# A change to a kernel

A Trainium2 kernel in raw Bass. Each change is traced through the code before it is run; then its result is given, and at the end why.

## The inputs

From the reference program:

~~~python
D_MODEL = 1024
BATCH = 1
SEQ = 1024
DEPTH = 1
N_MIXERS = 2
N_MEM = 256
MIX_WIDTH = 3 * D_MODEL // 4
MEM_HEADS = 4
MEM_HEAD_DIM = D_MODEL // 16
MEM_WIDTH = MEM_HEADS * MEM_HEAD_DIM
CHUNK = 64
GLA_HEADS = 4
GLA_KEY_WIDTH = D_MODEL // 2
GLA_DK = GLA_KEY_WIDTH // GLA_HEADS
GLA_DV = MIX_WIDTH // GLA_HEADS
GLA_GATE_RANK = 16
GLA_GATE_NORMALIZER = 16.0
GLA_IN_WIDTH = 2 * GLA_KEY_WIDTH + 2 * MIX_WIDTH + GLA_GATE_RANK + MEM_WIDTH
HG_EXPAND = 128
HG_HEADS = MIX_WIDTH // HG_EXPAND
HG_DK = HG_EXPAND
HG_DV = MIX_WIDTH // HG_HEADS
HG_IN_WIDTH = 4 * MIX_WIDTH + MEM_WIDTH
N_GROUPS = 4
EXPERTS_PER_GROUP = 4
N_EXPERTS = N_GROUPS * EXPERTS_PER_GROUP
EXPERT_FF = 256
TOP_K_IN_GROUP = 2
NORM_EPS = 1e-6
kernel_name = 'hybrid_gla_hgrn2_memxattn_hmoe'
_drawn_inputs = setup_inputs
def setup_inputs(seed: int = 0) -> dict:
    key = jax.random.key(seed)
    ks = jax.random.split(key, 24)
    n_gla = (DEPTH + N_MIXERS - 1) // N_MIXERS
    n_hg = DEPTH // N_MIXERS
    def nrm(k, shape, scale):
        return jax.random.normal(k, shape, jnp.float32) * scale
    def gain(k, shape):
        return 1.0 + 0.02 * jax.random.normal(k, shape, jnp.float32)
    return {
        'x': nrm(ks[0], (BATCH, SEQ, D_MODEL), 1.0),
        'mem': nrm(ks[1], (BATCH, N_MEM, D_MODEL), 1.0),
        'mix_norm': gain(ks[2], (DEPTH, D_MODEL)),
        'ffn_norm': gain(ks[3], (DEPTH, D_MODEL)),
        'mem_norm': gain(ks[4], (DEPTH, D_MODEL)),
        'final_norm': gain(ks[5], (D_MODEL,)),
        'gla_w_in': nrm(ks[6], (n_gla, D_MODEL, GLA_IN_WIDTH), D_MODEL ** -0.5),
        'gla_w_gate_up': nrm(ks[7], (n_gla, GLA_GATE_RANK, GLA_KEY_WIDTH), GLA_GATE_RANK ** -0.5),
        'gla_b_gate': nrm(ks[8], (n_gla, GLA_KEY_WIDTH), 0.1),
        'gla_out_norm': gain(ks[9], (n_gla, GLA_DV)),
        'hg_w_in': nrm(ks[10], (n_hg, D_MODEL, HG_IN_WIDTH), D_MODEL ** -0.5),
        'hg_lower_bounds': nrm(ks[11], (DEPTH, MIX_WIDTH), 0.1),
        'hg_out_norm': gain(ks[12], (n_hg, HG_DV)),
        'w_mem_kv': nrm(ks[13], (DEPTH, D_MODEL, 2 * MEM_WIDTH), D_MODEL ** -0.5),
        'w_out': nrm(ks[14], (DEPTH, MIX_WIDTH + MEM_WIDTH, D_MODEL), (MIX_WIDTH + MEM_WIDTH) ** -0.5),
        'w_group': nrm(ks[15], (DEPTH, D_MODEL, N_GROUPS), D_MODEL ** -0.5),
        'b_group': nrm(ks[16], (DEPTH, N_GROUPS), 0.01),
        'w_router': nrm(ks[17], (DEPTH, D_MODEL, N_EXPERTS), D_MODEL ** -0.5),
        'b_router': nrm(ks[18], (DEPTH, N_EXPERTS), 0.01),
        'w_up': nrm(ks[19], (DEPTH, N_EXPERTS, D_MODEL, 2 * EXPERT_FF), D_MODEL ** -0.5),
        'w_down': nrm(ks[20], (DEPTH, N_EXPERTS, EXPERT_FF, D_MODEL), EXPERT_FF ** -0.5),
    }
def setup_inputs(seed=0):
    import zlib
    import numpy as np
    out = dict(_drawn_inputs(seed))
    spreads = {}
    factors = {'mem_norm': 8.0,
     'final_norm': 7.313,
     'gla_out_norm': 16.558,
     'b_group': 36.59,
     'b_router': 51.831,
     'ffn_norm': 7.44,
     'gla_b_gate': 2.939}
    for name, (base, spread) in spreads.items():
        noise = np.random.default_rng([zlib.crc32(name.encode()), seed]).standard_normal(out[name].shape)
        drawn = base * np.exp(spread * noise) if base else spread * noise
        out[name] = __import__('jax').numpy.asarray(drawn.astype(out[name].dtype))
    for name, factor in factors.items():
        out[name] = (out[name] * factor).astype(out[name].dtype)
    return out
~~~

## The kernel

This version passes the check below. Parts that the changes do not touch are left out, as marked.

~~~python
from contextlib import ExitStack
import concourse.bass as bass
from concourse import mybir
P = 128
class Chain:
    def __init__(self, eng, sem):
        self.eng, self.sem, self.base, self.n, self.turn, self.per = eng, sem, 0, 0, 0, 0
    def link(self, ins):
        ins.then_inc(self.sem, 1)
        self.n += 1
        self.eng.wait_ge(self.sem, self.turn * self.per + (self.base + self.n))
    def enter(self, turn, per):
        self.turn, self.per = turn, per
    def leave(self, turns):
        assert self.n - self.start == self.per, (self.n - self.start, self.per)
        self.base += self.per * (turns - 1)
        self.turn = 0
    def mark(self):
        self.start = self.n
def hybrid_layer(nc, x, mem, mix_norm, ffn_norm, mem_norm, final_norm, gla_w_in, gla_w_gate_up,
# ... lines 21 to 26 left out
    T, D = x.shape[1], x.shape[2]
    N_MEM = mem.shape[1]
    TILES, KD = T // P, D // P
    HEADS = 4
    KEY = gla_w_gate_up.shape[2]
    RANK = gla_w_gate_up.shape[1]
    DV = gla_out_norm.shape[1]
    MIX = HEADS * DV
# ... lines 35 to 39 left out
    GROUPS = w_group.shape[2]
    EXPERTS = w_router.shape[2]
    PER = EXPERTS // GROUPS
    FF = w_down.shape[2]
    KF = FF // P
# ... lines 45 to 48 left out
    LEVELS = 7
    CHOICES = 2
    BLOCKS = (T * CHOICES + EXPERTS * (P - 1)) // P
# ... lines 52 to 61 left out
    with ExitStack() as ctx:
        def sb(name, shape, dt=f32):
            return ctx.enter_context(nc.sbuf_tensor(name, shape, dt))
        def sem(name):
            return ctx.enter_context(nc.semaphore(name))
        def sems(name, n):
            return [sem(f"{name}{i}") for i in range(n)]
# ... lines 69 to 71 left out
        mqT = sb("mqT", [P, 2, T])
        fac = sb("fac", [P, 3, 512])
# ... lines 74 to 76 left out
        k_decayed = sb("k_decayed", [P, HEADS, P])
        k_decayedT = sb("k_decayedT", [P, HEADS, P])
        mq_tile = sb("mq_tile", [P, 2, P])
        state = sb("state", [P, HEADS, DV])
        mix = sb("mix", [P, HEADS, DV])
        gate = sb("gate", [P, HEADS, DV])
        out_gain = sb("out_gain", [P, 1, DV])
        mem_kT = sb("mem_kT", [P, 2, N_MEM])
        mem_v = sb("mem_v", [P, MTILES, MEMW])
# ... lines 86 to 93 stand in the diff
        eps = sb("eps", [P, 4])
        spare = sb("spare", [P, 2])
        sumsq, meansq, rstd = stat[:, 0:2], stat[:, 2:4], stat[:, 4:6]
        neg_max, row_sum, row_inv = stat[:, 8:12], stat[:, 12:16], stat[:, 16:20]
# ... lines 98 to 100 left out
        xT = region_a[:, :].rearrange("p (k t) -> p k t", k=KD)
        qT = acts[:, 0:4096].rearrange("p (h t) -> p h t", h=HEADS)
        kT = acts[:, 4096:8192].rearrange("p (h t) -> p h t", h=HEADS)
# ... lines 104 to 116 left out
        h_tile, u_tile = region_a[:, 0:1024], region_a[:, 1024:2048]
        uT = region_a[:, 2048:3072].rearrange("p (k t) -> p k t", k=KD)
# ... lines 119 to 123 left out
        psum = [ctx.enter_context(nc.psum_tensor(f"bank{b}", [P, 512], f32)) for b in range(8)]
        def heads_of(bank):
            return psum[bank][:, :].rearrange("p (h t) -> p h t", h=HEADS)
        def cols(bank, n, parts):
            return psum[bank][:, 0:n].rearrange("p (a b) -> p a b", a=parts)
        small_loaded, gains_loaded = sem("small_loaded"), sem("gains_loaded")
        out_gain_loaded, ffn_gain_loaded = sem("out_gain_loaded"), sem("ffn_gain_loaded")
        pool_step, dve_step = sem("pool_step"), sem("dve_step")
        ident_built, half_built, state_zero = sem("ident_built"), sem("half_built"), sem("state_zero")
        masks_built = sem("masks_built")
# ... lines 134 to 140 left out
        filled, drained = sems("bank_filled", 8), sems("bank_drained", 8)
        arg_ready, exp_ready, fac_used = sem("arg_ready"), sem("exp_ready"), sems("fac_used", 3)
        kd_ready, mq_ready, decay_ready = sem("kd_ready"), sem("mq_ready"), sem("decay_ready")
        negmax_ready, probs_ready = sem("negmax_ready"), sem("probs_ready")
        tanh_ready, o_sq_ready, o_sumsq_ready = sem("tanh_ready"), sem("o_sq_ready"), sem("o_sumsq_ready")
# ... lines 146 to 151 stand in the diff
        w_loaded, y_stored, gathered = sems("w_loaded", 3), sems("y_stored", 3), sems("gathered", 3)
        idx_ready = sem("idx_ready")
        rows_filled, rowsT_low, rowsT_high = sem("rows_filled"), sem("rowsT_low"), sem("rowsT_high")
        up_filled, silu_ready, hid_ready = sem("up_filled"), sem("silu_ready"), sem("hid_ready")
        hidT_filled, hidT_ready, down_filled = sem("hidT_filled"), sem("hidT_ready"), sem("down_filled")
        y_low, y_high = sem("y_low"), sem("y_high")
        final_gain_loaded = sem("final_gain_loaded")
        ya_loaded, yb_loaded, h_loaded = sems("ya_loaded", 2), sems("yb_loaded", 2), sems("h_loaded", 2)
        slot_copied = sem("slot_copied")
        sum_ready, f_sumsq, f_rstd = sem("sum_ready"), sem("f_sumsq"), sem("f_rstd")
        out_ready, out_stored = sem("out_ready"), sems("out_stored", 2)
# ... lines 163 to 165 left out
        JOBS = ([(0, "mem_k", g, 0) for g in range(2)] + [(0, "mem_v", m, 0) for m in range(MTILES)]
                + [(1, "rank", 0, s) for s in range(2)] + [(1, "mem_q", g, s) for g in range(2) for s in range(2)]
                + [(2, "k", h, s) for h in range(HEADS) for s in range(2)]
                + [(3, "q", h, s) for h in range(HEADS) for s in range(2)]
                + [(4 + n, "vg", n, t) for n in range(3) for t in range(TILES)])
        GATES_BEFORE = next(n for n, j in enumerate(JOBS) if j[1] == "q")
        GATE_JOBS = [(h, s) for h in range(HEADS) for s in range(2)]
# ... lines 173 to 179 stand in the diff
            for d in dims:
                n *= d
            v = rt[:, at:at + n]
            if len(dims) == 2:
                return v.rearrange("p (a b) -> p a b", a=dims[0])
            if len(dims) == 3:
                return v.rearrange("p (a b c) -> p a b c", a=dims[0], b=dims[1])
            return v
# ... lines 188 to 205 left out
        G, E, TG, TE = GROUPS, EXPERTS, TILES * GROUPS, TILES * EXPERTS
# ... lines 207 to 216 left out
        extra, extra_upto, code_low, code_high = small(1408, E), small(1424, E), small(1440, E), small(1456, E)
        slot_f, row_f, block_f = small(1488, 2, TILES), small(1504, 2, TILES), small(1520, 2, TILES)
        token_id = small(1536, TILES)
        weight = small(1552, 2, TILES)
        upto_cmp = small(1600, EXTRA, E)
        block_iota, row_iota = small(1856, BLOCKS), small(1920, P)
        tri = small(2048, P)
        ones = small(2176, P)
# ... lines 225 to 230 stand in the diff
        expert_table = ints[:, 128:128 + BLOCKS]
        iota_i = ints[:, 256:256 + P]
        idx_tile = ints[:, 400:403]
# ... lines 234 to 254 left out
        def at_tile(t):
            return slice(t * P, t * P + P) if isinstance(t, int) else ds(t * P, P)
        def one_tile(t):
            return slice(t, t + 1) if isinstance(t, int) else ds(t, 1)
        def hold(eng, sem, value):
            if not (isinstance(value, int) and value <= 0):
                eng.wait_ge(sem, value)
        block = ctx.enter_context(nc.Block())
        @block.sync
        def _(sp):
            sp.dma_start(mix_gain, mix_norm[0:1, :].partition_broadcast(P).rearrange("p a n -> p (a n)")).then_inc(gains_loaded, 16)
            sp.dma_start(mem_gain, mem_norm[0:1, :].partition_broadcast(P).rearrange("p a n -> p (a n)")).then_inc(gains_loaded, 16)
# ... lines 267 to 282 left out
            sp.dma_start(ffn_gain, ffn_norm[0:1, :].partition_broadcast(P).rearrange("p a n -> p (a n)")).then_inc(ffn_gain_loaded, 16)
            with sp.Fori(0, TILES) as t:
                sp.wait_ge(h_stored, t * 16)
                sp.wait_ge(u_ready, t)
# ... lines 287 to 289 left out
                sp.wait_ge(u_ready, t + 1)
                sp.dma_start(u_dram[ds(t * P, P), :], u_tile).then_inc(u_stored, 16)
# ... lines 292 to 314 left out
            sp.dma_start(final_gain, final_norm.rearrange("(a n) -> a n", a=1).partition_broadcast(P).rearrange("p a n -> p (a n)")).then_inc(final_gain_loaded, 16)
# ... lines 316 to 325 left out
        def _(pool):
            c = Chain(pool, pool_step)
            pool.dma_start(b_gate[:, :], gla_b_gate[0].rearrange("(h p) -> p h", p=P), allow_slow_non_contiguous=True).then_inc(small_loaded, 16)
            pool.dma_start(w_gate, gla_w_gate_up[0]).then_inc(small_loaded, 16)
# ... lines 330 to 337 stand in the diff
            pool.memset(eps[:, :], EPS)
            pool.memset(minus_half[:, :], -0.5).then_inc(half_built, 1)
            c.link(pool.memset(ident[:, :], 0.0))
            pool.affine_select(out=ident[:, :], in_=ident[:, :], compare_op=ALU.not_equal, fill=1.0, base=0,
                               pattern=[[-1, P]], channel_multiplier=1).then_inc(ident_built, 1)
            pool.wait_ge(half_built, 1)
            def wait_apart(*waits):
                for s, v in waits:
                    pool.wait_ge(s, v)
                pool.tensor_tensor(spare[:, 0:1], minus_half[:, 0:1], minus_half[:, 0:1], ALU.mult)
# ... lines 348 to 367 left out
            def exponent(t, f):
                bt = bT[:, :, at_tile(t)]
                hold(pool, fac_used[f % 3], t * 3 + f // 3)
                if f == 0:
                    f0 = fac[:, 0, :].rearrange("p (h t) -> p h t", h=HEADS)
                    pool.tensor_tensor(f0, bt[:, :, P - 1:P].to_broadcast([P, HEADS, P]), bt, ALU.subtract).then_inc(arg_ready, 1)
                    return
                s = (P // 2) >> (f - 2)
                fh = fac[:, f % 3, :].rearrange("p (h b a s) -> p h b a s", h=HEADS, a=2, s=s)
                bh = bt.rearrange("p h (b a s) -> p h b a s", a=2, s=s)
# ... lines 378 to 391 stand in the diff
                    for f in range(4, LEVELS + 2):
                        exponent(t, f)
                    g_t = vg[:, one_tile(t), MIX:2 * MIX].rearrange("p a (h d) -> p (a h) d", h=HEADS)
                    wait_apart((tanh_ready, t + 1))
                    c.link(pool.tensor_tensor(gate[:, :, :], gate[:, :, :], g_t, ALU.mult))
# ... lines 397 to 411 stand in the diff
            pool.wait_ge(h_stored, 16 * TILES)
            c.link(pool.memset(ones, 1.0))
            c.link(pool.affine_select(out=tri, in_=ones, compare_op=ALU.is_gt, fill=0.0, base=0,
# ... lines 415 to 418 left out
            c.link(pool.tensor_scalar(expert_base, iota_i[:, 0:E], float(P), None, ALU.mult))
# ... lines 420 to 456 left out
        def _(act):
# ... lines 458 to 460 left out
            def evac_low(i, u, dst):
                act.wait_ge(x_transposed[u], i + 1)
                act.activation(dst, cols(2 * u, 512, 4), ACT.Copy).then_inc(xT_low[u], 1)
# ... lines 464 to 472 left out
            act.wait_ge(small_loaded, 16 * 6)
            for n, job in enumerate(JOBS):
                if n == GATES_BEFORE:
                    for m, (h, s) in enumerate(GATE_JOBS):
# ... lines 477 to 480 left out
                        act.activation(log_term[u], psum[2 + u][:, :], ACT.Abs, bias=b_gate[:, h:h + 1]).then_inc(gate_log[u], 1)
# ... lines 482 to 493 left out
            def factor(t, f):
                if f == 1:
                    hold(act, fac_used[1], t * 3)
                    act.activation(fac[:, 1, :].rearrange("p (h t) -> p h t", h=HEADS), bT[:, :, at_tile(t)], ACT.Exp,
                                   scale=GATE_SCALE).then_inc(exp_ready, 1)
# ... lines 499 to 515 stand in the diff
                    hold(act, drained[5], t * 3)
                    act.activation(decay_all.unsqueeze(2), bT[:, :, at_tile(t)][:, :, P - 1:P], ACT.Exp, scale=GATE_SCALE).then_inc(decay_ready, 1)
                    factor(t, 4)
                    act.wait_ge(negmax_ready, t + 1)
                    hold(act, probs_ready, t)
                    hold(act, filled[5], t * 3)
                    for n in range(MHEADS):
                        ins = act.activation(probs[:, n, :], cols(4 + n // 2, 512, 2)[:, n % 2, :], ACT.Exp,
                                             bias=neg_max[:, n:n + 1], scale=M_SCALE, accum_out=row_sum[:, n:n + 1])
                        if n % 2:
                            ins.then_inc(drained[4 + n // 2], 1)
                    factor(t, 5)
                if s is not None:
                    act.wait_ge(filled[7], s * 3 + 1)
                    hold(act, filled[3], s * 3)
                    act.activation(catT[:, 0:4, :], heads_of(7), ACT.Copy).then_inc(drained[7], 1)
                if t is not None:
                    for f in range(6, LEVELS + 2):
                        factor(t, f)
                    g_t = vg[:, one_tile(t), MIX:2 * MIX].rearrange("p a (h d) -> p (a h) d", h=HEADS)
                    hold(act, mix_ready, t)
                    act.activation(gate[:, :, :], g_t, ACT.Tanh, scale=0.5).then_inc(tanh_ready, 1)
# ... lines 538 to 553 stand in the diff
            act.wait_ge(exp_arg, 2)
            act.activation(w_sec, w_sec, ACT.Exp).then_inc(exp_done, 1)
            def evac_rows(j, u):
                act.wait_ge(rows_filled, j + 1)
                act.activation(rowsT[:, u, 0:4, :], heads_of(0), ACT.Copy).then_inc(rowsT_low, 1)
            def gate_and_y(j, i, u):
                act.wait_ge(up_filled, j + 1)
                act.activation(silu[:, u, :], psum[2][:, 0:FF], ACT.Silu).then_inc(silu_ready, 1)
            def evac_y(j, i, u):
                act.wait_ge(down_filled, j + 1)
                act.wait_ge(y_stored[u], i * 16)
                act.activation(y_rows[:, u, 0:512], psum[4][:, :], ACT.Copy).then_inc(y_low, 1)
# ... lines 566 to 580 left out
        def _(dve):
            c = Chain(dve, dve_step)
            def wait_apart(*waits):
                for s, v in waits:
                    hold(dve, s, v)
                dve.memset(spare[:, 1:2], 0.0)
# ... lines 587 to 597 left out
            def norm_tile(i, u, gain):
# ... lines 599 to 601 left out
                dve.scalar_tensor_tensor(x_norm[:, u, :], x_in[:, u, :], rstd[:, u:u + 1], gain, ALU.mult, ALU.mult).then_inc(norm_ready[u], 1)
            def evac_high(i, u, dst):
                dve.wait_ge(x_transposed[u], i + 1)
                dve.tensor_copy(dst, cols(2 * u + 1, 512, 4)).then_inc(xT_high[u], 1)
# ... lines 606 to 614 left out
            dve.wait_ge(small_loaded, 16 * 6)
            for n, job in enumerate(JOBS):
                if n == GATES_BEFORE:
                    for m, (h, s) in enumerate(GATE_JOBS):
# ... lines 619 to 622 left out
                        dve.tensor_scalar(min_term[u], psum[2 + u][:, :], b_gate[:, h:h + 1], 0.0, ALU.add, ALU.min).then_inc(gate_min[u], 1)
                        dve.wait_ge(gate_min[u], m // 2 + 1)
                        dve.wait_ge(gate_log[u], m // 2 * 3 + 3)
                        for q in range(4):
                            part = slice(q * P, (q + 1) * P)
                            ins = dve.tensor_tensor_scan(bT[:, h, s * 512 + q * P:s * 512 + (q + 1) * P], min_term[u][:, part],
                                                         log_term[u][:, part], 0.0, ALU.add, ALU.subtract)
                        ins.then_inc(gate_summed[u], 1)
                if n % 2 == 1:
                    dve.wait_ge(job_filled[n % 4], n // 4 + 1)
                    dst, src, scale = job_result(job, n)
                    dve.tensor_scalar(dst, src, scale, None, ALU.mult).then_inc(job_drained[n % 4], 1)
            dve.wait_ge(state_zero, 1)
            for b in (0, 2):
# ... lines 637 to 647 stand in the diff
                qh = qT[:, :, at_tile(t)].rearrange("p h (b a s) -> p h b a s", a=2, s=s)
# ... lines 649 to 674 stand in the diff
                                                       cols(4 + h // 2, 2 * DV, 2)[:, h % 2, :], ALU.mult, ALU.add)
                        if h % 2:
                            ins.then_inc(drained[4 + h // 2], 1)
                    dve.wait_ge(o_sq_ready, s + 1)
# ... lines 679 to 685 stand in the diff
                    dve.wait_ge(o_rstd_ready, s + 1)
                    hold(dve, filled[3], s * 3)
                    for b in (3, 2):
                        dve.tensor_tensor(mix[:, 2 * (b - 2):2 * (b - 1), :], cols(b, 2 * DV, 2),
                                          o_rstd[:, 2 * (b - 2):2 * (b - 1)].unsqueeze(2).to_broadcast([P, 2, DV]), ALU.mult).then_inc(drained[b], 1)
                if t is not None:
                    hold(dve, drained[5], t * 3)
# ... lines 693 to 695 left out
                    dve.tensor_scalar(neg_max, neg_max, M_SCALE, None, ALU.mult).then_inc(negmax_ready, 1)
                    keep(t, 0)
                    level(t, 2)
                if s is not None:
                    dve.wait_ge(filled[3], s * 3 + 2)
                    dve.tensor_copy(catT[:, 4:6, :], cols(3, 2 * P, 2)).then_inc(drained[3], 1)
                if t is not None:
# ... lines 703 to 705 left out
                    level(t, 4)
# ... lines 707 to 709 left out
                    dve.tensor_tensor(probs[:, :, :], probs[:, :, :], row_inv.unsqueeze(2).to_broadcast([P, MHEADS, N_MEM]), ALU.mult).then_inc(probs_ready, 1)
                    keep(t, 3)
                    level(t, 5)
# ... lines 713 to 719 stand in the diff
                    dve.tensor_copy(probsT[:, 0:2, :, :].rearrange("p h m t -> p (h m) t"), heads_of(4)).then_inc(drained[4], 1)
                    keep(t, 6)
                    keep(t, 7)
# ... lines 723 to 754 stand in the diff
                c.link(dve.tensor_tensor(equal, values, best.unsqueeze(2).to_broadcast(wide), ALU.is_equal))
                c.link(dve.tensor_copy(seen, equal[:, :, 0]))
                c.link(dve.tensor_copy(hot[:, :, 0], equal[:, :, 0]))
# ... lines 758 to 782 left out
            dve.tensor_tensor(member, a_te, b_te, ALU.add).then_inc(member_ready, 1)
# ... lines 784 to 818 left out
            for n in range(2 * TILES):
# ... lines 820 to 824 left out
                dve.tensor_scalar(block_hot[u], block_iota, block_f[:, choice, t:t + 1], token_id[:, t:t + 1],
                                  ALU.is_equal, ALU.mult).then_inc(hot_ready, 1)
            dve.wait_ge(table_filled, 1)
            dve.tensor_copy(token_table, psum[2][:, 0:BLOCKS]).then_inc(tables_ready, 1)
            def evac_rows(j, u):
                dve.wait_ge(rows_filled, j + 1)
                dve.tensor_copy(rowsT[:, u, 4:8, :], heads_of(1)).then_inc(rowsT_high, 1)
            def moe_dve(j, i, u, last=False):
                dve.wait_ge(silu_ready, j + 1)
                dve.tensor_tensor(hid[:, u, :], psum[2][:, FF:2 * FF], silu[:, u, :], ALU.mult).then_inc(hid_ready, 1)
# ... lines 835 to 837 left out
                dve.tensor_copy(hidT[:, u, :, :], cols(3, KF * P, KF)).then_inc(hidT_ready, 1)
                dve.wait_ge(down_filled, j + 1)
                dve.wait_ge(y_stored[u], i * 16)
                dve.tensor_copy(y_rows[:, u, 512:1024], psum[5][:, :]).then_inc(y_high, 1)
# ... lines 842 to 847 left out
            with dve.Fori(0, TILES // 2) as i:
                for u in range(2):
# ... lines 850 to 852 left out
                    dve.scalar_tensor_tensor(h_in[:, u, :], y_a[:, u, :], weight[:, 0, ds(t, 1)], h_in[:, u, :], ALU.mult, ALU.add).then_inc(sum_ready, 1)
                    dve.wait_ge(sum_ready, i * 4 + (2 * u + 1))
                    dve.wait_ge(yb_loaded[u], i * 16 + 16)
                    dve.scalar_tensor_tensor(h_in[:, u, :], y_b[:, u, :], weight[:, 1, ds(t, 1)], h_in[:, u, :], ALU.mult, ALU.add).then_inc(sum_ready, 1)
                for u in range(2):
# ... lines 858 to 860 left out
                    dve.scalar_tensor_tensor(o_out[:, u, :], h_in[:, u, :], rstd[:, u:u + 1], final_gain, ALU.mult, ALU.mult).then_inc(out_ready, 1)
        @block.tensor
        def _(pe):
            pe.wait_ge(ident_built, 1)
            def turn(dst, src, inc=None):
                ins = pe.transpose(dst, src, ident[:, :])
                if inc is not None:
                    ins.then_inc(inc, 1)
# ... lines 869 to 884 left out
            for n, (c, kind, g, s) in enumerate(JOBS):
                if n == GATES_BEFORE:
                    pe.wait_ge(small_loaded, 16 * 6)
# ... lines 888 to 904 left out
                for k in range(KD):
# ... lines 906 to 917 left out
                    ins = pe.matmul(o, a, b, start=(k == 0), stop=(k == KD - 1))
                ins.then_inc(job_filled[n % 4], 1)
# ... lines 920 to 926 left out
            def use(bank, tile, k):
                hold(pe, drained[bank], tile * USES[bank] + k)
            def out_projection(s):
# ... lines 930 to 933 left out
                for b in (2, 3):
                    for k in range(KD):
                        ins = pe.matmul(psum[b][:, :], catT[:, k, :], w_out_half[b - 2][:, k, :], start=(k == 0), stop=(k == KD - 1))
                        if k == KD - 1:
                            ins.then_inc(filled[b], 1)
                        yield
            def mix_pe(t, s):
                mix_flat = mix[:, :, :].rearrange("p h d -> p (h d)")
                if t is not None:
                    v_t = vg[:, one_tile(t), 0:MIX].rearrange("p a (h d) -> p (a h) d", h=HEADS)
                    pe.wait_ge(fac_used[0], t * 3 + 1)
# ... lines 945 to 947 left out
                    pe.wait_ge(mq_ready, t + 1)
                    for b in (4, 5):
                        use(b, t, 0)
                        part = slice((b - 4) * MHD, (b - 3) * MHD)
                        for e in range(2):
                            ins = pe.matmul(cols(b, 512, 2)[:, e, :], mq_tile[part, e, :], mem_kT[part, e, :], start=True, stop=True)
                        ins.then_inc(filled[b], 1)
# ... lines 955 to 979 left out
                if t is not None:
                    pe.wait_ge(drained[4], t * 3 + 2)
                    pe.wait_ge(drained[5], t * 3 + 2)
                    use(6, t, 1)
                    for place in range(MHEADS):
                        h = 2 * (place % 2) + place // 2
                        o = psum[6][(h % 2) * MHD:(h % 2 + 1) * MHD, (h // 2) * P:(h // 2 + 1) * P]
# ... lines 987 to 1008 stand in the diff
                        use(b, t, 0)
                        for e in range(2):
                            h = 2 * (b - 2) + e
                            o = cols(b, 2 * DV, 2)[:, e, :]
                            pe.matmul(o, scoresT[:, h, :], v_t[:, h, :], start=True, stop=False)
# ... lines 1014 to 1023 stand in the diff
                if lvl < LEVELS:
                    f = lvl + 2
# ... lines 1026 to 1032 stand in the diff
                ins.then_inc(filled[b], 1)
            mix_pe(0, None)
# ... lines 1035 to 1040 stand in the diff
            flat = member.rearrange("p t e -> p (t e)")
            pe.matmul(psum[0][:, 0:TE], tri, flat, start=True, stop=True)
            pe.matmul(psum[1][:, 0:TE], ones, flat, start=True, stop=True).then_inc(rank_filled, 1)
            for n in range(2 * TILES):
                pe.wait_ge(hot_ready, n + 1)
                ins = pe.matmul(psum[2][:, 0:BLOCKS], row_hot[n % 2], block_hot[n % 2], start=(n == 0), stop=(n == 2 * TILES - 1))
                ins.then_inc(hot_used if n < 2 * TILES - 1 else table_filled, 1)
# ... lines 1048 to 1054 left out
            def moe_pe(j, i, u, last=False):
# ... lines 1056 to 1059 left out
                for k in range(KD):
                    ins = pe.matmul(psum[2][:, 0:2 * FF], rowsT[:, u, k, :], up_w[u][:, k, :], start=(k == 0), stop=(k == KD - 1))
                ins.then_inc(up_filled, 1)
# ... lines 1063 to 1071 left out
                for n in range(2):
                    for k in range(KF):
                        ins = pe.matmul(psum[4 + n][:, :], hidT[:, u, k, :], down_w[u][:, k, n * 512:(n + 1) * 512], start=(k == 0), stop=(k == KF - 1))
                ins.then_inc(down_filled, 1)
# ... lines 1076 to 1099 left out
~~~

## The check

Each version is built for the chip and then run in the instruction-level simulator with its race detector on. The run must end, and the outputs must be finite and agree with the reference within bounds. A version can fail by a data race, a semaphore race, a deadlock, NaN or inf, wrong values, a read of memory that it has not written, or a refusal by the build. The simulator fills memory that was never written with NaN and refuses most reads of bytes that still belong to an earlier tile.

## Change 1, to the kernel above

~~~diff
--- before.py
+++ after.py
@@ -86,8 +86,8 @@
         masks = sb("masks", [P, LEVELS + 1, P], u8)
         ident = sb("ident", [P, P])
         w_route = sb("w_route", [P, KD, GROUPS + EXPERTS])
-        b_route = sb("b_route", [P, GROUPS + EXPERTS])
-        logits = sb("logits", [P, TILES, GROUPS + EXPERTS])
+        b_route = sb("b_route", [GROUPS + EXPERTS, 1])
+        logitsT = sb("logitsT", [GROUPS + EXPERTS, T])
         b_gate = sb("b_gate", [P, HEADS])
         stat = sb("stat", [P, 48])
         minus_half = sb("minus_half", [P, 4])
@@ -146,6 +146,7 @@
         o_rstd_ready, mix_ready = sem("o_rstd_ready"), sem("mix_ready")
         x_tile_loaded, h_sumsq_ready, h_rstd_ready = sem("x_tile_loaded"), sem("h_sumsq_ready"), sem("h_rstd_ready")
         u_ready, h_stored, u_stored = sem("u_ready"), sem("h_stored"), sem("u_stored")
+        logits_filled = sem("logits_filled")
         exp_arg, exp_done, ones_built = sem("exp_arg"), sem("exp_done"), sem("ones_built")
         member_ready, rank_filled, hot_ready = sem("member_ready"), sem("rank_filled"), sem("hot_ready")
         hot_used, table_filled, tables_ready = sem("hot_used"), sem("table_filled"), sem("tables_ready")
@@ -173,7 +174,13 @@
         def last_job(chunk):
             return max(n for n, j in enumerate(JOBS) if j[0] == chunk)
         w_out_half = [ring[:, 1, :, :], ring[:, 0, :, :]]
-        USES = [4, 4, 3, 3, 3, 3, 2, 3]
+        USES = [4, 5, 2, 3, 3, 3, 2, 3]
+        def scores_at(t, lvl):
+            if lvl % 2 == 0:
+                return t * 4 + lvl // 2
+            return lvl // 2 if isinstance(t, int) and t == 0 else t * 5 + (lvl // 2 - 1)
+        def rowsT_at(t, s):
+            return s * 5 + (4 if t is None else 8)
         rt = region_a
         def small(at, *dims):
             n = 1
@@ -225,6 +232,7 @@
         expert_f = small(2304, BLOCKS)
         one_minus = small(2368, E)
         expert_base = small(2384, E)
+        logits = small(4224, TILES, G + E)
         ints = rt[:, 2560:3200].bitcast(i32)
         slot_i, row_i, block_i = ints[:, 0:16], ints[:, 16:32], ints[:, 32:48]
         token_table = ints[:, 64:64 + BLOCKS]
@@ -330,8 +338,8 @@
             pool.dma_start(out_gain[:, :, :], gla_out_norm[0:1, :].partition_broadcast(P)).then_inc(out_gain_loaded, 16)
             pool.dma_start(w_route[:, :, 0:G], w_group[0].rearrange("(k p) n -> p k n", p=P), allow_slow_non_contiguous=True).then_inc(small_loaded, 16)
             pool.dma_start(w_route[:, :, G:G + E], w_router[0].rearrange("(k p) n -> p k n", p=P), allow_slow_non_contiguous=True).then_inc(small_loaded, 16)
-            pool.dma_start(b_route[:, 0:G], b_group[0:1, :].partition_broadcast(P).rearrange("p a n -> p (a n)")).then_inc(small_loaded, 16)
-            pool.dma_start(b_route[:, G:G + E], b_router[0:1, :].partition_broadcast(P).rearrange("p a n -> p (a n)")).then_inc(small_loaded, 16)
+            pool.dma_start(b_route[0:G, :], b_group.rearrange("a n -> n a"), allow_slow_non_contiguous=True).then_inc(small_loaded, 16)
+            pool.dma_start(b_route[G:G + E, :], b_router.rearrange("a n -> n a"), allow_slow_non_contiguous=True).then_inc(small_loaded, 16)
             mask_rows = acts[:, 16384:16384 + 3 * P].bitcast(i32)
             pool.iota(mask_rows[:, 0:P], [[1, P]], base=0, channel_multiplier=0)
             pool.iota(mask_rows[:, P:2 * P], [[0, P]], base=0, channel_multiplier=1).then_inc(masks_built, 1)
@@ -378,14 +386,11 @@
                 mid = bh[:, :, :, 1, 0:1].to_broadcast([P, HEADS, P // (2 * s), s])
                 pool.tensor_tensor(fh[:, :, :, 0, :], mid, bh[:, :, :, 0, :], ALU.subtract)
                 pool.tensor_tensor(fh[:, :, :, 1, :], bh[:, :, :, 1, :], mid, ALU.subtract).then_inc(arg_ready, 1)
-            def mix_pool(t, s):
-                if t is not None:
-                    for f in (0, 2, 3):
-                        exponent(t, f)
+            def mix_pool(t, s, ahead=True):
                 if s is not None:
                     pool.wait_ge(o_sumsq_ready, s + 1)
                     rms(o_rstd, o_meansq, o_sumsq, 4).then_inc(o_rstd_ready, 1)
-                    pool.wait_ge(drained[2], s * 3 + 1)
+                    pool.wait_ge(drained[2], s * 2 + 1)
                     pool.wait_ge(drained[3], s * 3 + 1)
                     pool.tensor_tensor(mix[:, :, :], mix[:, :, :], gate[:, :, :], ALU.mult).then_inc(mix_ready, 1)
                 if t is not None:
@@ -397,15 +402,21 @@
                     wait_apart()
                     c.link(pool.tensor_tensor(gate[:, :, :], gate[:, :, :], g_t, ALU.add))
                     c.link(pool.tensor_tensor(gate[:, :, :], gate[:, :, :], out_gain[:, :, :].to_broadcast([P, HEADS, DV]), ALU.mult))
+                if t is not None and ahead:
+                    for f in (0, 2, 3):
+                        exponent(t + 1, f)
                 if s is not None:
                     pool.wait_ge(h_sumsq_ready, s + 1)
                     rms(h_rstd, h_meansq, h_sumsq, 1).then_inc(h_rstd_ready, 1)
+            for f in (0, 2, 3):
+                exponent(0, f)
             mix_pool(0, None)
-            with pool.Fori(1, TILES) as t:
+            with pool.Fori(1, TILES - 1) as t:
                 c.enter(t - 1, 5)
                 c.mark()
                 mix_pool(t, t - 1)
-            c.leave(TILES - 1)
+            c.leave(TILES - 2)
+            mix_pool(TILES - 1, TILES - 2, ahead=False)
             mix_pool(None, TILES - 1)
             pool.wait_ge(drained[7], TILES * USES[7])
             pool.wait_ge(u_stored, 16 * TILES)
@@ -499,17 +510,15 @@
                 else:
                     act.wait_ge(arg_ready, t * 8 + max(f, 1))
                     act.activation(fac[:, f % 3, :], fac[:, f % 3, :], ACT.Exp, scale=GATE_SCALE).then_inc(exp_ready, 1)
-            def mix_act(t, s):
-                if t is not None:
-                    for f in range(4):
-                        factor(t, f)
+            def mix_act(t, s, ahead=True):
                 if s is not None:
                     hold(act, o_sumsq_ready, s)
                     for b in (3, 2):
-                        act.wait_ge(filled[b], s * 3 + 1)
+                        act.wait_ge(filled[b], s * USES[b] + 1)
                         ins = act.activation(o_sq[:, 2 * (b - 2):2 * (b - 1), :], cols(b, 2 * DV, 2), ACT.Square, scale=DV ** -0.5)
                     ins.then_inc(o_sq_ready, 1)
                 if t is not None:
+                    factor(t, 1)
                     act.wait_ge(filled[6], t * 2 + 1)
                     hold(act, filled[5], t * 3)
                     act.activation(k_decayedT[:, :, :], heads_of(6), ACT.Copy).then_inc(drained[6], 1)
@@ -538,16 +547,22 @@
                     act.wait_ge(filled[5], t * 3 + 2)
                     hold(act, filled[6], t * 2)
                     act.activation(probsT[:, 2:4, :, :].rearrange("p h m t -> p (h m) t"), heads_of(5), ACT.Copy).then_inc(drained[5], 1)
-                if s is not None:
-                    act.wait_ge(drained[2], s * 3 + 2)
+                    if ahead:
+                        for f in (0, 2, 3):
+                            factor(t + 1, f)
+                if s is not None:
+                    act.wait_ge(drained[2], s * 2 + 2)
                     act.wait_ge(drained[3], s * 3 + 3)
                     hold(act, u_stored, s * 16)
                     act.activation(u_tile, h_tile, ACT.Square, scale=D ** -0.5, accum_out=h_sumsq).then_inc(h_sumsq_ready, 1)
                     act.wait_ge(filled[7], s * 3 + 2)
                     act.activation(uT[:, 0:4, :], heads_of(7), ACT.Copy).then_inc(drained[7], 1)
+            for f in (0, 2, 3):
+                factor(0, f)
             mix_act(0, None)
-            with act.Fori(1, TILES) as t:
+            with act.Fori(1, TILES - 1) as t:
                 mix_act(t, t - 1)
+            mix_act(TILES - 1, TILES - 2, ahead=False)
             mix_act(None, TILES - 1)
             act.wait_ge(exp_arg, 1)
             act.activation(g_exp, g_exp, ACT.Exp).then_inc(exp_done, 1)
@@ -637,11 +652,11 @@
                 dve.wait_ge(job_drained[b], len(range(b, len(JOBS), 4)))
             dve.wait_ge(ffn_gain_loaded, 16)
             def heads_done(t):
-                return 0 if isinstance(t, int) and t == 0 else (t - 1) * 3 + 1
+                return 0 if isinstance(t, int) and t == 0 else (t - 1) * 2 + 1
             def level(t, lvl):
                 f, s = lvl + 2, (P // 2) >> lvl
-                dve.wait_ge(exp_ready, t * 9 + (f + 1))
-                hold(dve, filled[lvl % 2], t * 4 + lvl // 2)
+                dve.wait_ge(exp_ready, t * 9 + (f + 1 if f > 3 else f))
+                hold(dve, filled[lvl % 2], scores_at(t, lvl))
                 fh = fac[:, f % 3, :].rearrange("p (h b a s) -> p h b a s", h=HEADS, a=2, s=s)
                 oh = qk[:, lvl % 2, :, :].rearrange("p h (b a s) -> p h b a s", a=2, s=s)
                 kh = kT[:, :, at_tile(t)].rearrange("p h (b a s) -> p h b a s", a=2, s=s)
@@ -649,26 +664,27 @@
                 dve.tensor_tensor(oh[:, :, :, 0, :], kh[:, :, :, 0, :], fh[:, :, :, 0, :], ALU.mult)
                 dve.tensor_tensor(oh[:, :, :, 1, :], qh[:, :, :, 1, :], fh[:, :, :, 1, :], ALU.mult).then_inc(fac_used[f % 3], 1)
             def keep(t, lvl):
-                before = (filled[2], heads_done(t)) if lvl == 0 else (drained[(lvl - 1) % 2], t * 4 + ((lvl - 1) // 2 + 1))
-                wait_apart((filled[lvl % 2], t * 4 + (lvl // 2 + 1)), before)
+                before = (filled[2], heads_done(t)) if lvl == 0 else (drained[(lvl - 1) % 2], scores_at(t, lvl - 1) + 1)
+                wait_apart((filled[lvl % 2], scores_at(t, lvl) + 1), before)
                 mask = masks[:, lvl:lvl + 1, :].to_broadcast([P, HEADS, P])
                 dve.copy_predicated(scoresT[:, :, :], mask, heads_of(lvl % 2)).then_inc(drained[lvl % 2], 1)
-            def mix_dve(t, s):
-                fac_heads = [fac[:, f, :].rearrange("p (h t) -> p h t", h=HEADS) for f in range(2)]
+            fac_heads = [fac[:, f, :].rearrange("p (h t) -> p h t", h=HEADS) for f in range(2)]
+            def start_tile(t):
+                dve.wait_ge(exp_ready, t * 9 + 1)
+                hold(dve, filled[6], t * 2)
+                dve.tensor_tensor(k_decayed[:, :, :], kT[:, :, at_tile(t)], fac_heads[0], ALU.mult).then_inc(fac_used[0], 1)
+                hold(dve, filled[5], t * 3 - 1 if not isinstance(t, int) else max(t * 3 - 1, 0))
+                dve.tensor_scalar(mq_tile[:, :, :], mqT[:, :, at_tile(t)], 1.0, None, ALU.mult).then_inc(mq_ready, 1)
+                level(t, 0)
+                level(t, 1)
+            def mix_dve(t, s, ahead=True):
                 if t is not None:
                     kt, qt = kT[:, :, at_tile(t)], qT[:, :, at_tile(t)]
-                    dve.wait_ge(exp_ready, t * 9 + 1)
-                    hold(dve, filled[6], t * 2)
-                    dve.tensor_tensor(k_decayed[:, :, :], kt, fac_heads[0], ALU.mult).then_inc(fac_used[0], 1)
-                    hold(dve, filled[5], t * 3)
-                    dve.tensor_scalar(mq_tile[:, :, :], mqT[:, :, at_tile(t)], 1.0, None, ALU.mult).then_inc(mq_ready, 1)
-                    level(t, 0)
-                    level(t, 1)
                 if s is not None:
                     for b in (4, 5):
                         dve.wait_ge(filled[b], s * 3 + 3)
                     for b in (2, 3):
-                        dve.wait_ge(filled[b], s * 3 + 1)
+                        dve.wait_ge(filled[b], s * USES[b] + 1)
                     dve.wait_ge(decay_ready, s + 1)
                     for h in range(HEADS):
                         ins = dve.scalar_tensor_tensor(state[:, h, :], state[:, h, :], decay_all[:, h:h + 1],
@@ -679,7 +695,7 @@
                     hold(dve, o_rstd_ready, s)
                     dve.tensor_reduce(o_sumsq, o_sq[:, :, :], AX.X, ALU.add).then_inc(o_sumsq_ready, 1)
                 if t is not None:
-                    dve.wait_ge(exp_ready, t * 9 + 2)
+                    dve.wait_ge(exp_ready, t * 9 + 4)
                     hold(dve, filled[2], heads_done(t))
                     dve.tensor_tensor(q_decayed[:, :, :], qt, fac_heads[1], ALU.mult).then_inc(fac_used[1], 1)
                 if s is not None:
@@ -713,7 +729,7 @@
                     keep(t, 4)
                     level(t, 6)
                     keep(t, 5)
-                    dve.wait_ge(filled[1], t * 4 + 3)
+                    dve.wait_ge(filled[1], scores_at(t, 5) + 1)
                     dve.tensor_scalar(qk[:, 1, :, :], kt, 1.0, None, ALU.mult).then_inc(kd_ready, 1)
                     dve.wait_ge(filled[4], t * 3 + 2)
                     hold(dve, filled[6], t * 2)
@@ -723,32 +739,37 @@
                 if s is not None:
                     dve.wait_ge(x_tile_loaded, s * 16 + 16)
                     for b in (2, 3):
-                        dve.wait_ge(filled[b], s * 3 + b)
+                        dve.wait_ge(filled[b], s * USES[b] + b)
                         half = slice((b - 2) * 512, (b - 1) * 512)
                         dve.tensor_tensor(h_tile[:, half], h_tile[:, half], psum[b][:, :], ALU.add).then_inc(drained[b], 1)
                 if t is not None:
                     dve.wait_ge(filled[6], t * 2 + 2)
                     hold(dve, filled[3], t * 3)
                     dve.tensor_copy(catT[:, 6:8, :], cols(6, 2 * P, 2)).then_inc(drained[6], 1)
-                if s is not None:
-                    dve.wait_ge(drained[2], s * 3 + 2)
+                    if ahead:
+                        start_tile(t + 1)
+                if s is not None:
+                    dve.wait_ge(drained[2], s * 2 + 2)
                     dve.wait_ge(drained[3], s * 3 + 3)
                     dve.wait_ge(h_rstd_ready, s + 1)
                     hold(dve, u_stored, s * 16)
                     dve.scalar_tensor_tensor(u_tile, h_tile, h_rstd, ffn_gain, ALU.mult, ALU.mult).then_inc(u_ready, 1)
-                    dve.wait_ge(filled[2], s * 3 + 3)
-                    dve.tensor_copy(uT[:, 4:8, :], heads_of(2)).then_inc(drained[2], 1)
+                    dve.wait_ge(filled[1], rowsT_at(t, s) + 1)
+                    dve.tensor_copy(uT[:, 4:8, :], heads_of(1)).then_inc(drained[1], 1)
                     dve.wait_ge(filled[7], s * 3 + 3)
-                    dve.tensor_tensor(logits[:, one_tile(s), :].rearrange("p a n -> p (a n)"), psum[7][:, 0:G + E], b_route[:, :], ALU.add).then_inc(drained[7], 1)
+                    dve.tensor_scalar(logitsT[:, at_tile(s)], psum[7][0:G + E, 0:P], b_route[:, 0:1], None, ALU.add).then_inc(drained[7], 1)
+            start_tile(0)
             mix_dve(0, None)
-            with dve.Fori(1, TILES) as t:
+            with dve.Fori(1, TILES - 1) as t:
                 c.enter(t - 1, 3)
                 c.mark()
                 mix_dve(t, t - 1)
-            c.leave(TILES - 1)
+            c.leave(TILES - 2)
+            mix_dve(TILES - 1, TILES - 2, ahead=False)
             mix_dve(None, TILES - 1)
             dve.wait_ge(ones_built, 1)
-            dve.wait_ge(drained[7], TILES * USES[7])
+            dve.wait_ge(logits_filled, 1)
+            c.link(dve.tensor_copy(logits, cols(3, TILES * (G + E), TILES)))
             wide = [P, TILES, G]
             gl, el = logits[:, :, 0:G], logits[:, :, G:G + E].rearrange("p t (g e) -> p t g e", g=G)
             def first_of(hot, values, best):
@@ -987,22 +1008,8 @@
                         for m in range(MTILES):
                             ins = pe.matmul(o, mem_v[:, m, h * MHD:(h + 1) * MHD], probsT[:, place, m, :], start=(m == 0), stop=(m == MTILES - 1))
                     ins.then_inc(filled[6], 1)
-                    for b in (4, 5):
-                        for e in range(2):
-                            h = 2 * (b - 4) + e
-                            ins = pe.matmul(cols(b, 2 * DV, 2)[:, e, :], k_decayedT[:, h, :], v_t[:, h, :], start=True, stop=True)
-                        ins.then_inc(filled[b], 1)
-                if s is not None:
-                    pe.wait_ge(u_ready, s + 1)
-                    use(7, s, 1)
-                    for k in range(4):
-                        turn(heads_of(7)[:, k, :], u_tile[:, k * P:(k + 1) * P], filled[7] if k == 3 else None)
-                    use(2, s, 2)
-                    for k in range(4, 8):
-                        turn(heads_of(2)[:, k - 4, :], u_tile[:, k * P:(k + 1) * P], filled[2] if k == 7 else None)
-                if t is not None:
-                    for b in (0, 1):
-                        pe.wait_ge(drained[b], t * 4 + 4)
+                    pe.wait_ge(drained[0], scores_at(t, 6) + 1)
+                    pe.wait_ge(drained[1], scores_at(t, 7) + 1)
                     pe.wait_ge(fac_used[1], t * 3 + 1)
                     hold(pe, drained[5], t * 3)
                     for b in (3, 2):
@@ -1014,10 +1021,24 @@
                             ins = pe.matmul(o, q_decayed[:, h, :], state[:, h, :], start=False, stop=True)
                         ins.then_inc(filled[b], 1)
                 if s is not None:
+                    pe.wait_ge(u_ready, s + 1)
+                    use(7, s, 1)
+                    for k in range(4):
+                        turn(heads_of(7)[:, k, :], u_tile[:, k * P:(k + 1) * P], filled[7] if k == 3 else None)
+                    hold(pe, drained[1], rowsT_at(t, s))
+                    for k in range(4, 8):
+                        turn(heads_of(1)[:, k - 4, :], u_tile[:, k * P:(k + 1) * P], filled[1] if k == 7 else None)
+                if t is not None:
+                    for b in (4, 5):
+                        for e in range(2):
+                            h = 2 * (b - 4) + e
+                            ins = pe.matmul(cols(b, 2 * DV, 2)[:, e, :], k_decayedT[:, h, :], v_t[:, h, :], start=True, stop=True)
+                        ins.then_inc(filled[b], 1)
+                if s is not None:
                     pe.wait_ge(drained[7], s * 3 + 2)
-                    pe.wait_ge(drained[2], s * 3 + 3)
+                    pe.wait_ge(drained[1], rowsT_at(t, s) + 1)
                     for k in range(KD):
-                        ins = pe.matmul(psum[7][:, 0:G + E], uT[:, k, :], w_route[:, k, :], start=(k == 0), stop=(k == KD - 1))
+                        ins = pe.matmul(psum[7][0:G + E, 0:P], w_route[:, k, :], uT[:, k, :], start=(k == 0), stop=(k == KD - 1))
                     ins.then_inc(filled[7], 1)
             def chunk_scores(t, lvl):
                 b = lvl % 2
@@ -1026,7 +1047,7 @@
                     pe.wait_ge(fac_used[f % 3], t * 3 + (f // 3 + 1))
                 else:
                     pe.wait_ge(kd_ready, t + 1)
-                use(b, t, lvl // 2)
+                hold(pe, drained[b], scores_at(t, lvl))
                 for h in range(HEADS):
                     moving = qk[:, b, h, :] if lvl < LEVELS else qT[:, h, at_tile(t)]
                     ins = pe.matmul(heads_of(b)[:, h, :], qk[:, b, h, :], moving, start=True, stop=True)
@@ -1035,6 +1056,11 @@
             with pe.Fori(1, TILES) as t:
                 mix_pe(t, t - 1)
             mix_pe(None, TILES - 1)
+            pe.wait_ge(drained[7], TILES * USES[7])
+            pe.wait_ge(drained[3], TILES * USES[3])
+            for t in range(TILES):
+                ins = pe.transpose(psum[3][:, t * (G + E):(t + 1) * (G + E)], logitsT[:, t * P:(t + 1) * P], ident[0:G + E, 0:G + E])
+            ins.then_inc(logits_filled, 1)
             pe.wait_ge(member_ready, 1)
             pe.wait_ge(drained[0], TILES * USES[0])
             pe.wait_ge(drained[1], TILES * USES[1])
~~~

### Trace

1. The hunks in order.
 - Storage: `b_route` becomes [20, 1]. `logits` leaves its own tensor and `logitsT` [20, T] enters.
 - New semaphore `logits_filled`.
 - `USES` for bank 1 goes 4→5 and for bank 2 goes 3→2. `scores_at` and `rowsT_at` are new.
 - `logits` becomes `small(4224, 8, 20)` in `region_a`.
 - The two `b_route` DMAs target partitions 0:4 and 4:20.
 - Pool: exponents 0, 2, 3 move one tile ahead. The loop is `Fori(1, TILES - 1)` with a peeled last tile.
 - Act: factors 0, 2, 3 move ahead, and factor 1 stays in the tile.
 - DVE: `level` and `keep` take new counts. `start_tile(t + 1)` runs before the `u_tile` block. The upper half of `uT` comes from bank 1, and logits are written transposed.
 - PE: heads move earlier, `u_tile` transposes go to banks 7 and 1, and state products come after them. The logits matmul swaps its operands. Eight final transposes go into bank 3.

2. Storage and bias. `b_group.rearrange("a n -> n a")` is [4, 1] with DEPTH 1, and `b_router` gives [16, 1]. There are still two increments of 16, so `small_loaded` at 16 * 6 keeps its meaning. Together the DMAs write all 20 partitions that the add reads. `logitsT` costs 4096 bytes where the old tensor cost 640. The total cannot be formed from the printed lines.

3. Operands of the new logits path. The matmul has stationary `w_route[:, k, :]` (128 x 20) and moving `uT[:, k, :]` (128 x 128), so the output is 20 x 128 at `psum[7][0:G + E, 0:P]`, within one bank. DVE reads it from PSUM with a [20, 1] scalar in SBUF, which is legal. The final transposes read [20, 128] and write [128, 20], eight times, for 160 columns. Their target, bank 3, is waited on to `TILES * USES[3]` = 24, and `drained[7]` to 24 shows every `logitsT` column written. The DVE copy then waits for `logits_filled` at 1. This path is ordered.

4. Do the factor counts agree? Act now produces f = 0, 2, 3, 1, 4, 5, 6, 7, 8 for each tile, with f = 1 at position 4. `level` waits for `f + 1 if f > 3 else f`: level 0 (f=2) waits for 2, level 1 (f=3) for 3, level 2 (f=4) for 5. `q_decayed` waits for `t * 9 + 4`. Pool's order stays 0, 2, 3, 4..8, which matches act's wait on `t * 8 + max(f, 1)`. The counts agree.

5. Can the lookahead block on `fac`? Slot 0 holds f = 0, 3, 6. Pool's `exponent(t + 1, 0)` needs `fac_used[0]` at 3t+3, given by level 4 of tile t. f=2 needs `fac_used[2]` at 3t+3, from level 6. f=3 needs `fac_used[0]` at 3t+4, given by the first multiply of `start_tile(t + 1)`. That multiply needs only factor 0, so the exchange among pool, act and DVE moves. None of these steps waits for `h_rstd_ready`.

6. Chains: with TILES = 8 the pool and DVE loops have six trips, t = 1..6. `c.leave(TILES - 2)` adds the five missing trips, and the peeled tile continues with static counts. The move of exponents adds no `c.link`, so `per` stays 5 and 3.

7. Bank 2 has two fills per tile, heads and projection. For s = 0 the state update waits for `s * 2 + 1` = 1 and the projection add for `s * USES[b] + b` = 2. `heads_done(1)` is 1 and `heads_done(2)` is 3. These match.

8. Bank 1 fills, counted by hand. Tile 0 fills it with levels 1, 3, 5, 7: fills 1 to 4. `mix_pe(1, 0)` adds levels 1, 3, 5, 7 of tile 1: fills 5 to 8, as `scores_at(1, 1)` = 4 and `scores_at(1, 7)` = 7 say. Then the transposes of `u_tile` are held by `rowsT_at(1, 0)` = 8 and make fill 9. Tile 2's level 1 is fill 10, with `scores_at(2, 1)` = 2 * 5 - 1 = 9. As PSUM bank ordering the numbering is consistent, and the last one, `rowsT_at(None, 7)` = 39, gives total 40.

9. The same number is used on DVE as the guard for `qk[:, 1]`: `hold(dve, filled[lvl % 2], scores_at(t, lvl))` in `level`. Does `start_tile` ask for a fill that comes too late?
 - `start_tile(0)`: level 1 holds at 0, so nothing.
 - `start_tile(1)`, inside `mix_dve(0, None)`: holds at 4, met by tile 0's level 7. This passes.
 - First loop trip, t = 1, s = 0: `start_tile(2)` runs level 0, with `filled[0]` at 8, met by four fills each from tiles 0 and 1. It then runs level 1 with `filled[1]` at 9.

10. Fill 9 follows `pe.wait_ge(u_ready, s + 1)`, here `u_ready` >= 1. The only printed increment of `u_ready` is on `dve.scalar_tensor_tensor(u_tile, h_tile, h_rstd, ffn_gain, ...)`. In `mix_dve(1, 0)` that instruction stands after `if ahead: start_tile(t + 1)`. In tile 0 s is None, so `u_ready` is still 0. DVE waits for `filled[1]` = 9 while it stands at 8. PE waits for `u_ready` = 1 while it stands at 0.

11. Could another increment free either one? Score fills for tile 2 come in PE's next trip, behind the same wait. The projection increments `filled[2]` and `filled[3]`, and the jobs phase uses `job_filled`. The DVE queue is strict FIFO, so the wait cannot be passed. Some `mix_pe` lines are left out, yet a further bank 1 fill there would break the count of five per tile on which `USES[1]`, `scores_at` and `rowsT_at` agree.

12. Does DVE reach that point? Before it come `keep(1, 7)`, the projection adds and the copy from bank 6. PE issues the scores, the projection, the memory products and the heads of tile 1 before its `u_ready` wait. The heads wait for `scores_at(1, 6) + 1` = 8 on bank 0 and 8 on bank 1, which DVE's drains supply. Both engines arrive, on every schedule.

13. Other moved accesses: `mq_tile` is rewritten after `filled[5]` at 3t+2, later than the fill that read it. State products now follow the heads, and DVE's update still waits for both. No earlier race shows in tile 0 or the start of tile 1.

14. Weighing: the crossed wait of steps 9 and 10 is certain and comes in the first loop trip, before any output is stored. The forecast is a hang, with DVE on `filled[1]` and PE on `u_ready`.

Verdict before the run: it deadlocks (chance of passing: 3 in 100).

### Result

The version deadlocked.

~~~text
DeadlockException: Deadlock detected!
simulate(): machine quiescent with 8 timeline(s) still parked — deadlock:
  Core 0: PE waits for DVE, DVE waits for PE.
  The program has branches, so an instruction said to be still to come may never run.
  Core 0: PE is stuck at I-3290 (EventSemaphore, just before kernel.py:887): u_ready (Sem176) is 0 and must be >= 1. DVE I-1911 (TensorScalarPtr, kernel.py:756) would add 1, but comes 5 instructions after I-1899, where DVE is stuck; 2 more instructions would add to it.
  Core 0: DVE is stuck at I-1899 (TensorTensor, kernel.py:664): bank_filled1 (Sem143) is 8 and must be >= 9. PE I-3105 (Matmult, kernel.py:1053) adds 1 on each pass of its loop, and PE is stuck in that loop at I-3290; 5 more instructions would add to it.
  Core 0: PL is stuck at I-490 (TensorTensor, kernel.py:357): o_sumsq_ready (Sem170) is 1 and must be >= 2. DVE I-1662 (TensorReduce, kernel.py:696) adds 1 on each pass of its loop, and DVE is stuck in that loop at I-1899; 2 more instructions would add to it.
  Core 0: ACT is stuck at I-1205 (Activation, kernel.py:559): bank_filled7 (Sem149) is 1 and must be >= 2. PE I-3115 (Matmult, kernel.py:887) adds 1 on each pass of its loop, and PE is stuck in that loop at I-3290; 5 more instructions would add to it.
  Core 0: SP is stuck at I-128 (DMACopy, kernel.py:299): u_ready (Sem176) is 0 and must be >= 1. DVE I-1911 (TensorScalarPt
~~~

## Trying a fix

Steps 9 and 10 found it: DVE's `level` in `start_tile(2)` wants `bank_filled1` at 9, PE wants `u_ready` at 1. The `qk[:, 1]` guard needs only level 7's fill, number 8; fill 9 reads `u_tile`. From tile 2 on, level 1 must wait for t * 5 - 2.

~~~diff
--- before.py
+++ after.py
@@ -657,5 +657,6 @@
                 f, s = lvl + 2, (P // 2) >> lvl
                 dve.wait_ge(exp_ready, t * 9 + (f + 1 if f > 3 else f))
-                hold(dve, filled[lvl % 2], scores_at(t, lvl))
+                after_rows = lvl == 1 and not (isinstance(t, int) and t < 2)
+                hold(dve, filled[lvl % 2], t * 5 - 2 if after_rows else scores_at(t, lvl))
                 fh = fac[:, f % 3, :].rearrange("p (h b a s) -> p h b a s", h=HEADS, a=2, s=s)
                 oh = qk[:, lvl % 2, :, :].rearrange("p h (b a s) -> p h b a s", a=2, s=s)
~~~

For t = 2 the wait is 8, which PE reaches before `u_ready`; for t = 7 it is 33, the fill of tile 6's level 7. Tiles 0 and 1 keep 0 and 4. The transposes that make the next fill read no `qk`, and PE completes in order, so no semaphore race arises. PSUM waits stay untouched. Remaining risk: the hang hid all later trips, the final transposes, and whether `logits` at column 4224 overlaps a left-out tile. Chance of passing: 84 in 100.

The patched version passed the check.

The run confirms the count: the check passes with `t * 5 - 2`, and the later trips, the final transposes and the new place of `logits` raise no fault in the simulator (the patched version was not run on a chip). The patch cures the fault. It still waits for the last reader of `qk[:, 1]` and gives up nothing of the lookahead. The printed code shows no other place to mend: levels 3 and 5 wait for their own tile's fills, and bank 0 takes score fills alone in this phase.

## Why change 1 failed

A guard on a buffer has to ask for no less than the fill by that buffer's last reader, and for no fill that depends on an instruction queued behind the guard. The number of fills that a shared bank has had so far is exactly that last reader's count only where the latest of them reads the buffer; here fill 9, the latest before tile 2's level 1, reads `u_tile`. Before the change `t * 4 + lvl // 2` served both, because bank 1 took four score fills a tile and the `u_tile` transposes went to banks 7 and 2. Besides, the next tile's `level` stood after the raising of `u_ready`.

By the code's own waits a chip would hang too: each engine waits for an increment queued behind the other's wait (not run).

The trace in hindsight. The forecast was right. Steps 9 and 10 decided it and hold. Step 11 argued around left-out `mix_pe` lines, and step 12 assumed their order; the message settles both, since DVE and PE stand exactly at the two waits. Step 8's fill numbering is borne out up to 8 by the failing run. The patched version keeps the total of 40 and the chain counts of step 6, so its pass supports them in the simulator.

To carry over. When work on the next tile is moved ahead of the current tile's tail, check each guard taken from a shared bank's fill count: it must ask for no less than the fill by the buffer's last reader, and the fill that it asks for must not depend on an instruction queued behind the guard.
